# A change to a kernel

A Trainium2 kernel in Tile. Each change is traced through the code before it is run; then its result is given, and at the end why.

## The inputs

From the reference program:

~~~python
D_MODEL = 1024
BATCH = 1
SEQ = 256
DEPTH = 2
HEAD_DIM = 64
A_HEADS = 8
A_KV_HEADS = 2
A_GROUP = A_HEADS // A_KV_HEADS
A_WINDOW = 128
A_BLOCK = 128
A_BAND_BLOCKS = 3
B_HEADS = 8
GRID_W = 64
B_MAX_ROWS = 8
B_WIN_C = 16
B_QBLOCK_C = 16
B_KBAND_C = 32
FFN_HIDDEN = -(-8 * D_MODEL // (3 * 256)) * 256
ROPE_THETA = 10000.0
EPS = 1e-6
NEG = -1e30
A_Q_W = A_HEADS * HEAD_DIM
A_KV_W = A_KV_HEADS * HEAD_DIM
B_W = B_HEADS * HEAD_DIM
IN_WIDTHS = [A_Q_W, A_KV_W, A_KV_W, B_W, B_W, B_W, D_MODEL, D_MODEL]
IN_COLS = sum(IN_WIDTHS)
IN_SPLITS = np.cumsum(IN_WIDTHS)[:-1].tolist()
N_HEADS_A = 8
HEAD_DIM_A = 64
D_A = N_HEADS_A * HEAD_DIM_A
ATTN_PATTERNS = ((128, 1), (512, 4), (2048, 16))
ATTN_BLOCK = 128
NUM_BUCKETS = 32
MAX_DISTANCE = 2048
N_HEADS_M = 4
HEAD_DIM_M = 128
D_M = N_HEADS_M * HEAD_DIM_M
CONV_K = 4
MLSTM_CHUNK = 128
P_IN = 3 * D_A + 2 * D_M
D_FF = 2816
N_EXPERTS = 8
TOP_K = 2
D_FF_E = 3584
N_DENSE = (DEPTH + 1) // 2
N_MOE = DEPTH // 2
def setup_inputs(seed=0):
    out = dict(first_inputs(seed))
    for name, value in second_inputs(seed + 1).items():
        if name != "x":
            out[name + "_2"] = value
    return out
def setup_inputs(seed=0):
    import zlib
    import numpy as np
    out = dict(_drawn_inputs(seed))
    spreads = {}
    factors = {'attn_norm_g': 7.415,
     'q_norm_a': 8.0,
     'k_norm_a': 8.0,
     'sink_a': 8.0,
     'q_norm_b': 8.0,
     'k_norm_b': 8.0,
     'rel_bias_b': 2.836,
     'rel_bias_2': 3.507,
     'b_gate_2': 8.0,
     'conv_b_2': 8.0,
     'm_norm_g_2': 25.453,
     'router_b_2': 8.0}
    for name, (base, spread) in spreads.items():
        noise = np.random.default_rng([zlib.crc32(name.encode()), seed]).standard_normal(out[name].shape)
        drawn = base * np.exp(spread * noise) if base else spread * noise
        out[name] = __import__('jax').numpy.asarray(drawn.astype(out[name].dtype))
    for name, factor in factors.items():
        out[name] = (out[name] * factor).astype(out[name].dtype)
    return out
~~~

## The kernel

This version passes the check below. Parts that the changes do not touch are left out, as marked.

~~~python
import contextlib
import math
import numpy as np
import concourse.bass as bass
import concourse.tile as tile
from concourse import mybir
F32 = mybir.dt.float32
F32R = mybir.dt.float32r
I32 = mybir.dt.int32
BF16 = mybir.dt.bfloat16
AF = mybir.ActivationFunctionType
ALU = mybir.AluOpType
AX = mybir.AxisListType
S, D, NL, FF, FE, NE = 256, 1024, 2, 2816, 3584, 8
NEG = -1e30
ALPHA = (2.0 * NL) ** 0.25
TWO_PI = 2.0 * math.pi
MAGIC = 12582912.0
_BUFS = {
    "raw": 4, "wh": 5, "wl": 5, "s2": 24, "bc": 2, "tiny": 40, "mm": 4, "ax": 4,
    "taps": 2, "bif": 2, "stats": 2, "rms": 4,
}
_AHEAD = 3
_START = 1
_SEG = [6, 4, 4]
_RANK = [0, 4, 1, 5, 2, 6, 3, 7]
_SMALL = 64
_ROOMS = [_SMALL if r > 3 else 128 for r in _RANK]
_QUADS = 2
_LEAD = 4
_BESIDE = 1
_APART = 4
_WAIT = {"m15": 4, "m16": 2, "x0": 4, "t": 13, "r": 31, "g": 3, "g0": 7, "h": 3, "h2": 2, "y": 3, "p": 2, "a0": 4, "a1": 0, "a2": 2, "q": 9, "k": 6, "b": 11, "s0": 0, "s1": 2, "s2": 5, "s3": 4, "s2x": 4, "s3x": 3, "o": 2, "mix": 3, "u": 5, "x": 3, "n0": 4, "n1": 1, "m0": 4, "m1": 1, "m2": 1, "m3": 0, "m4": 0, "m5": 2, "m6": 3, "m7": 3, "m8": 1, "m9": 4, "m10": 0, "m11": 3, "m12": 0, "m13": 7, "m14": 5}
_THEN = ["0", "1", "2", "3"] + ["raw"] * _BUFS["raw"] + ["xT"]
_CYCLES = [["0", "1", "2", "3", "s2a", "s2b", "s2c"] + _THEN[4:], _THEN]
# ... lines 36 to 42 left out
_WIDE = 8192
_COLS = {}
def _constants():
# ... lines 46 to 48 left out
    early["inv"] = np.tile((10000.0 ** (-np.arange(32, dtype=np.float64) / 32))[None, :], (128, 1))
# ... lines 50 to 58 left out
    cols["iota"] = np.tile(p[None, :] + 1.0, (128, 1))
    cols["fold"] = (p[:, None] % 8 == np.arange(8)[None, :]).astype(float)
    cols["rev8"] = np.tile((8.0 - np.arange(8))[None, :], (128, 1))
    cols["iota2"] = np.tile(p[None, :] % _SMALL + 1.0, (128, 1))
    cols["index8"] = np.tile(np.arange(8.0)[None, :], (128, 1))
    cols["tie8"] = np.tile(np.where(np.arange(8) == 0, 1000.0, -np.arange(8) / 16.0)[None, :], (128, 1))
    cols["rank8"] = np.tile(np.array(_RANK, float)[None, :], (128, 1))
    got = []
    for group, where in ((cols, False), (early, True)):
        at = 0
# ... lines 69 to 73 left out
_CST, _EARLY = _constants()
def _multiplicity():
    p = np.arange(128)[:, None]
    dist = np.concatenate([p - np.arange(128)[None, :], p + 128 - np.arange(256)[None, :]], axis=1)
    c = (
        ((dist >= 0) & (dist <= 128)).astype(int)
        + ((dist >= 0) & (dist <= 512) & (dist % 4 == 0))
        + ((dist >= 0) & (dist <= 2048) & (dist % 16 == 0))
    )
    return np.where(c > 0, np.log(np.maximum(c, 1)), NEG).astype(np.float32)
class _Nothing:
    shape = (128, 1)
    def __getattr__(self, name):
        return self
    def __call__(self, *a, **k):
        return self
    def __getitem__(self, i):
        return self
    def __enter__(self):
        return self
    def __exit__(self, *a):
        return None
    def __gt__(self, o):
        return self
class Weights:
    def __init__(self):
        self.pieces, self.parts = [], []
        self.size = {}
    def add(self, blocks, w, e, raw):
        name = "wpre" if e is None else "wexp"
        per, sub = 2048 // w, 1024 // w
        for i in range(0, len(blocks), per):
            part = blocks[i : i + per]
            n = len(part)
            key = (name, e)
            at = self.size.get(key, 0)
            self.size[key] = at + 128 * n * w
            for j in range(0, n, sub):
                self.parts.append((len(self.pieces), j, min(sub, n - j), raw))
            self.pieces.append((name, e, at, n, w, part))
class Stream:
# ... lines 115 to 118 left out
        self.done, self.held, self.lead, self.free = -1, True, _AHEAD, set()
        self.slots, last, used = [], {}, {}
# ... lines 121 to 134 left out
    def room(self, a, n, w):
        k = self.k
        if a == "raw":
            return [k.tl(k.ring, "raw", [128, n, w])], n
        if a[:2] == "s2":
            return [k.s2(1, 512) for _ in range(n)], 1
        if a == "xT":
            raw = k.tl(k.keep, "xTl", [128, 8, S], F32R).bitcast(F32)
            return [raw.rearrange("p a b -> p (a b)")[:, : n * w].rearrange("p (n w) -> p n w", w=w)], n
        at = 2048 * int(a)
        return [k.wide[:, at : at + n * w].rearrange("p (n w) -> p n w", w=w)], n
    def load(self, upto):
        k = self.k
        while self.loaded < len(self.order.pieces) and (self.loaded < upto if upto else self.slots[self.loaded][1] <= self.done):
# ... lines 149 to 159 left out
            for i, raw in enumerate(tiles):
                step = per if 0 < self.loaded < len(self.order.pieces) - 1 else 1024 // w
                for j in range(0, per, step):
                    k.nc.sync.dma_start(raw[:, j : j + step], src[:, per * i + j : per * i + j + step])
                    if k.between is not None:
                        k.between()
# ... lines 166 to 168 left out
    def ahead(self, upto):
# ... lines 170 to 172 left out
        while self.split < min(upto, len(parts)):
# ... lines 174 to 183 left out
            for i in range(0, m, step):
                h, l = wh[:, i : i + step], wl[:, i : i + step]
                raw = tiles[(j + i) // per][:, (j + i) % per : (j + i) % per + step]
                nc.scalar.copy(h, raw)
                nc.vector.tensor_tensor(l, raw, h.bitcast(F32), op=ALU.subtract)
            self.ready[self.split] = [(wh[:, i], wl[:, i]) for i in range(m)]
            self.split += 1
            if self.split == len(parts) or parts[self.split][0] != p:
                self.gone(p)
    def gone(self, p):
        del self.raw[p]
        self.free.add(p)
        while self.done + 1 in self.free:
            self.done += 1
        self.load(0)
    def next(self):
        self.used += 1
        self.ahead(max(self.used, min(self.used + self.lead, self.over + _BUFS["wh"])))
        return self.ready.pop(self.used - 1)
    def release(self):
        p, _, _, plain = self.order.parts[self.over]
        self.over += 1
        if plain and (self.over == len(self.order.parts) or self.order.parts[self.over][0] != p):
            self.gone(p)
        self.ahead(min(self.used + self.lead, self.over + _BUFS["wh"]))
class Transposed:
    def __init__(self, k, make):
        self.k, self.make = k, make
        self.tiles = None
        self.gens, self.r, self.rh = {}, [None, None], [None, None]
    def parts(self):
        if self.tiles is None:
            k = self.k
            self.tiles = [k.tl(k.keep, tag, [128, 8, S], F32R) for tag in ("xTh", "xTl")]
        return self.tiles
    def feed(self, t, n):
        self.gens[t, n] = None
        self.gens[t, n] = self.k.go(self.make(t, n, self))
    def cut(self, t, n, src):
        hi, lo = (a[:, 4 * n : 4 * n + 4, 128 * t : 128 * t + 128] for a in self.parts())
        self.k.split_T(lambda i: src[:, 128 * i : 128 * i + 128], 4, hi, lo)
    def all(self):
        self.k.finish(*self.gens.values())
    def __call__(self, t, k):
        self.k.finish(self.gens[t, k // 4])
        hi, lo = self.parts()
        return hi[:, k, 128 * t : 128 * t + 128], lo[:, k, 128 * t : 128 * t + 128]
class Kernel:
    def __init__(self, tc, io, upto="all", orders=None):
        self.tc, self.nc, self.io = tc, tc.nc, io
# ... lines 234 to 245 left out
    def tl(self, pool, tag, shape, dt=F32):
        self.uid += 1
        if self.dry:
            return _Nothing()
        return pool.tile(list(shape), dt, tag=tag, name=f"{tag}_{self.uid}", bufs=_BUFS.get(tag, 1))
    def s2(self, *shape, dt=F32):
        return self.tl(self.work, "s2", [128, *shape], dt)
    def row(self, *shape):
        return self.tl(self.work, "bc", [128, *shape])
    def tiny(self, *shape):
        return self.tl(self.small, "tiny", [128, *shape])
    def ax(self, *shape):
        return self.tl(self.psum, "ax", [128, *shape])
    def mm(self, *shape):
        return self.tl(self.psum, "mm", [128, *shape])
    def c(self, name):
        a, b, early = _COLS[name]
        return self.early[:, a:b] if early else self.cst[:, a:b]
    def w(self, name, i=0):
        at, n = _ROOM[name]
        return self.wide[:, at + n * i : at + n * i + n]
    def bcast_row(self, dst, src, queue=None):
        (queue or self.nc.gpsimd).dma_start(dst, src.partition_broadcast(128))
    def go(self, gen):
        self.side.append(gen)
        self.step(gen)
        return gen
    def step(self, gen):
        try:
            next(gen)
        except StopIteration:
            self.side.remove(gen)
    def tick(self):
        self.ticks += 1
        for g in list(self.side):
            if g in self.side:
                self.step(g)
    def wait(self, name):
        for _ in range(_WAIT[name]):
            yield
    def until(self, *gens):
        while any(g in self.side for g in gens):
            yield
    def finish(self, *gens):
        for g in gens:
            while g in self.side:
                self.tick()
    def begin(self, blocks, w=512, e=None, raw=False):
        if self.dry:
            self.order.add(blocks, w, e, raw)
    def parts(self, n, w=512):
        sub = 1024 // w
        for j in range(0, n, sub):
            m = min(sub, n - j)
            yield j, ([(_Nothing(), _Nothing())] * m if self.dry else self.stream.next())
    def used(self):
        if not self.dry:
            self.stream.release()
    def mac(self, out, x, w, first, last):
        nc = self.nc
        (xh, xl), (wh, wl) = x, w
        nc.tensor.matmul(out, xh, wh, start=first, stop=False)
        nc.tensor.matmul(out, xh, wl, start=False, stop=False)
        nc.tensor.matmul(out, xl, wh, start=False, stop=last)
# ... lines 310 to 313 left out
        def part(t, j, blocks):
            if out[t] is None:
                out[t] = self.mm(w)
            for i, b in enumerate(blocks):
                k = j + i
                self.mac(out[t], lhs(t, k), b, k == 0, k == nk - 1)
            if j + len(blocks) == nk:
                done(t, out[t])
            self.tick()
# ... lines 323 to 325 left out
        for _ in range(inner):
# ... lines 327 to 358 left out
    def evac(self, dst, src):
        nc = self.nc
        self.ev += 1
        if self.ev % 2:
            nc.scalar.copy(dst, src)
        else:
            nc.vector.tensor_copy(dst, src)
    def rstd(self, ss, shape, scale, eps):
        nc = self.nc
        r = self.tiny(*shape)
        mh = self.mhalf
        nc.vector.tensor_scalar(r, ss, scale, eps, op0=ALU.mult, op1=ALU.add)
        nc.gpsimd.tensor_tensor(r, r, mh.to_broadcast([128, *shape]), op=ALU.pow)
        return r
    def split_T(self, src, n, hi, lo, scale=None):
        nc = self.nc
        ps = self.ax(n, 128)
        for i in range(n):
            nc.tensor.transpose(ps[:, i], src(i), self.c("ident"))
        if scale is None:
            nc.scalar.copy(hi, ps)
            nc.vector.tensor_tensor(lo, ps, hi.bitcast(F32), op=ALU.subtract)
        else:
            nc.scalar.activation(hi, ps, AF.Copy, scale=scale)
            nc.vector.scalar_tensor_tensor(lo, ps, scale, hi.bitcast(F32), op0=ALU.mult, op1=ALU.subtract)
    def to_T(self, src, n, *dst):
        nc = self.nc
        ps = self.ax(n, 128)
        for i in range(n):
            nc.tensor.transpose(ps[:, i], src(i), self.c("ident"))
        m = n // len(dst)
        for i, d in enumerate(dst):
            self.evac(d, ps[:, m * i : m * i + m, 0 : d.shape[-1]])
    def plain(self, t, n, xT):
        z = slice(512 * n, 512 * n + 512)
        yield from self.wait("p")
        xT.cut(t, n, self.x[t][:, z])
# ... lines 396 to 415 left out
    def normed(self, g, b, routed=False):
        st = [self.tiny(2, 6) for _ in range(2)]
        def f(t, n, xT):
            nc = self.nc
            V = nc.vector
            x = self.x[t]
            V.bn_stats(st[t][:, n], x[:, 512 * n : 512 * n + 512])
            if n == 0:
                yield from self.until_set(xT.gens, (t, 1))
                yield from self.until(xT.gens[t, 1])
                return
            mv = self.tiny(2)
            V.bn_aggr(mv, st[t])
            r = self.rstd(mv[:, 1:2], (1,), 1.0, 1e-5)
            Z = [slice(512 * i, 512 * i + 512) for i in range(2)]
            for z in Z:
                V.scalar_tensor_tensor(x[:, z], x[:, z], mv[:, 0:1], g[:, z], op0=ALU.subtract, op1=ALU.mult)
            for z in Z:
                V.scalar_tensor_tensor(x[:, z], x[:, z], r, b[:, z], op0=ALU.mult, op1=ALU.add)
# ... lines 435 to 442 left out
    def until_set(self, d, key):
        while key not in d:
            yield
    def rope_tables(self):
        nc = self.nc
        pos = self.tiny(2)
        V = nc.gpsimd
        V.tensor_copy(pos, self.pos)
        ang, n, nh, nl, t0 = [self.s2(2, 32) for _ in range(5)]
        def less(a, v):
            V.tensor_scalar(t0, a, v, None, op0=ALU.mult)
            V.tensor_tensor(ang, ang, t0, op=ALU.subtract)
        for t in range(2):
            V.tensor_scalar(ang[:, t], self.c("inv"), pos[:, t : t + 1], None, op0=ALU.mult)
        V.tensor_scalar(n, ang, 1.0 / TWO_PI, MAGIC, op0=ALU.mult, op1=ALU.add)
        V.tensor_scalar(n, n, MAGIC, None, op0=ALU.subtract)
        V.tensor_scalar(nh, n, 1.0 / 4096, MAGIC, op0=ALU.mult, op1=ALU.add)
        V.tensor_scalar(nh, nh, MAGIC, 4096.0, op0=ALU.subtract, op1=ALU.mult)
        V.tensor_tensor(nl, n, nh, op=ALU.subtract)
        rest, parts = TWO_PI, []
        for _ in range(4):
# ... lines 464 to 471 left out
        V.tensor_scalar(n, ang, 1.0 / TWO_PI, MAGIC, op0=ALU.mult, op1=ALU.add)
        V.tensor_scalar(n, n, MAGIC, None, op0=ALU.subtract)
        for v in parts:
            less(n, v)
# ... lines 476 to 487 left out
    def rope_gains(self, g, scale, i):
        V = self.nc.vector
        gc, gs = (self.w("gain", 2 * i + j).rearrange("p (t c) -> p t c", t=2) for j in range(2))
        for half in range(2):
            a = slice(32 * half, 32 * half + 32)
            b = slice(32 - 32 * half, 64 - 32 * half)
            ga = g[:, None, a].to_broadcast([128, 2, 32])
            gb = g[:, None, b].to_broadcast([128, 2, 32])
            V.scalar_tensor_tensor(gc[:, :, a], self.cos, scale, ga, op0=ALU.mult, op1=ALU.mult)
            V.scalar_tensor_tensor(gs[:, :, a], self.sin if half else self.nsin, scale, gb, op0=ALU.mult, op1=ALU.mult)
        return gc, gs
    def head_norm(self, ps, nh, scale):
        nc = self.nc
        v = ps.rearrange("p (h d) -> p h d", d=64)
        q = self.s2(nh, 64)
        ss = self.tiny(nh)
        nc.scalar.activation(q, v, AF.Square, scale=scale)
        nc.vector.reduce_sum(ss, q, axis=AX.X)
        r = self.rstd(ss, (nh,), 1.0 / 64, 1e-6)
        for _ in range(5):
            yield
        nc.vector.scalar_tensor_tensor(q, v, scale, r[:, :, None].to_broadcast([128, nh, 64]), op0=ALU.mult, op1=ALU.mult)
        return q
    def rope(self, qn, nh, gains, t, out):
        V = self.nc.vector
        gc, gs = gains
        sw = self.s2(nh, 64)
        V.tensor_tensor(
            sw.rearrange("p h (two d) -> p h two d", two=2),
            qn.rearrange("p h (two d) -> p h two d", two=2)[:, :, ::-1, :],
            gs[:, t].rearrange("p (two d) -> p two d", two=2)[:, None].to_broadcast([128, nh, 2, 32]),
            op=ALU.mult,
        )
        V.tensor_tensor(qn, qn, gc[:, t, None].to_broadcast([128, nh, 64]), op=ALU.mult)
        V.tensor_tensor(out, qn, sw, op=ALU.add)
    def scores(self, t, h0, q, k, nk):
        ps = [self.ax(2, nk) for _ in range(2)]
        for i in range(2):
            for a in range(2):
                h = h0 + 2 * i + a
                self.nc.tensor.matmul(ps[a][:, i], q(t, h), k(h, nk), start=True, stop=True)
        return ps
    def softmax_quad(self, t, h0, q, k, v, bias, nk, sink, hi, lo, beside):
        nc = self.nc
        V = nc.vector
        nt = nk // 128
        ps = self.scores(t, h0, q, k, nk)
        P = [self.s2(2, nk) for _ in range(2)]
# ... lines 536 to 546 left out
        if sink is not None:
            es = self.tiny(2, 2)
            V.tensor_tensor(es, sink[:, h0 : h0 + 4].rearrange("p (i a) -> p a i", a=2), mx, op=ALU.subtract)
        yield from self.wait("s1")
        for a in range(2):
# ... lines 552 to 560 left out
        PT = []
# ... lines 562 to 577 left out
        nc.scalar.copy(hi[:, z], po)
        V.tensor_tensor(lo[:, z], po, hi[:, z].bitcast(F32), op=ALU.subtract)
    def attention(self, name, deps, q, k, v, bias, nk, sink, y, beside=None, turn=None):
        yield from self.until(*deps())
# ... lines 582 to 585 left out
        live = []
# ... lines 587 to 619 left out
            def hidden(j, t, ps):
                u = self.s2(2, 256)
                if xT.r[t] is None:
                    nc.scalar.activation(u[:, 0], ps[:, 0:256], AF.Silu)
                    nc.vector.tensor_tensor(u[:, 1], ps[:, 256:512], u[:, 0], op=ALU.mult)
                else:
                    nc.scalar.activation(u[:, 0], ps[:, 0:256], AF.Silu, scale=xT.r[t])
                    nc.vector.scalar_tensor_tensor(u[:, 1], ps[:, 256:512], xT.r[t], u[:, 0], op0=ALU.mult, op1=ALU.mult)
                yield from self.wait("u")
                d = self.s2(4, 128, dt=F32R)
                self.split_T(lambda i: u[:, 1, 128 * i : 128 * i + 128], 2, d[:, 0:2], d[:, 2:4])
                uT[j, t] = d
            gens = {}
            def start(j):
                return lambda t, ps: gens.__setitem__((j, t), self.go(hidden(j, t, ps)))
# ... lines 635 to 637 left out
            def lhs(t, k):
                j = done + k // 2
                self.finish(gens[j, t])
                d = uT[j, t]
                return d[:, k % 2], d[:, 2 + k % 2]
            last = done + seg == nj
            for n in range(2):
                def add(t, ps):
                    xs = x[t][:, 512 * n : 512 * n + 512]
                    if done == 0 and first != 1.0:
                        nc.vector.scalar_tensor_tensor(xs, xs, first, ps, op0=ALU.mult, op1=ALU.add)
                    else:
                        nc.vector.tensor_tensor(xs, xs, ps, op=ALU.add)
                    if last:
                        nxt.feed(t, n)
                self.project(lhs, 2 * seg, [(da, di, 512 * n, 512)], add, k0=2 * done, outer=4 if last and n else 0)
            done += seg
    def branches(self, G, which, l):
        V = self.nc.vector
        for br, (wait, y, arr, side) in enumerate(which):
            def lhs(t, k):
                self.finish(wait)
                return y[t][0][:, k], y[t][1][:, k]
            for n in range(2):
                def gated(t, ps):
                    self.finish(*self.late)
                    z = D * side + 512 * n
                    g = G[t][:, z : z + 512]
                    V.scalar_tensor_tensor(g, g, 1.0, ps, op0=ALU.add, op1=ALU.mult)
                    if br:
                        V.tensor_tensor(G[t][:, 512 * n : 512 * n + 512], G[t][:, 512 * n : 512 * n + 512], G[t][:, D + 512 * n : D + 512 * n + 512], op=ALU.add)
                        self.mixed[t, n] = self.go(self.mix(G, t, n))
                self.project(lhs, 4, [(arr, (l,), 512 * n, 512)], gated, outer=2 if br else 0)
    def mix(self, G, t, n):
        yield from self.wait("mix")
        hi, lo = self.s2(4, 128, dt=F32R), self.s2(4, 128, dt=F32R)
        self.split_T(lambda i: G[t][:, 512 * n + 128 * i : 512 * n + 128 * i + 128], 4, hi, lo, scale=0.5)
        self.mixed_T[t, n] = hi, lo
    def mixed_lhs(self, t, k):
        self.finish(self.mixed[t, k // 4])
        hi, lo = self.mixed_T[t, k // 4]
        return hi[:, k % 4], lo[:, k % 4]
    def heads_g(self, l):
        hg = self.w("heads", l)
        self.bcast_row(hg, self.io["heads_g"][l], self.nc.sync)
        return hg
    def first_block(self, l, xT, nxt, heads):
        nc = self.nc
        V = nc.vector
        io = self.io
# ... lines 688 to 695 left out
        G = [self.tl(self.keep, f"gate{t}", [128, 2 * D]) for t in range(2)]
        W = lambda c0, n: [("w_in", (l,), c0, n)]
# ... lines 698 to 701 left out
        def head_gains():
            for _ in range(4):
                yield
            yield from self.until(self.tables)
            gains["q"] = self.rope_gains(hg[:, 0:64], 0.125, 0)
            yield
            gains["k"] = self.rope_gains(hg[:, 64:128], 1.0, 1)
            V.tensor_scalar(gqb, hg[:, 128:192], 0.125, None, op0=ALU.mult)
        ready = self.go(head_gains())
        def prep_q(t, ps):
            qn = yield from self.head_norm(ps, 8, xT.r[t])
            yield from self.until(ready)
            yield
            self.rope(qn, 8, gains["q"], t, qn)
            yield from self.wait("q")
            d = self.s2(4, 128)
            f = qn.rearrange("p h d -> p (h d)")
            self.to_T(lambda i: f[:, 128 * i : 128 * i + 128], 4, d)
            qT[t] = d
        def prep_k(t, ps):
            nc.scalar.activation(va[:, t], ps[:, 128:256], AF.Copy, scale=xT.r[t])
            kn = yield from self.head_norm(ps[:, 0:128], 2, xT.r[t])
            yield
            kd = self.s2(2, 2, 64)
            self.rope(kn, 2, gains["k"], t, kd[:, :, 0])
            V.tensor_copy(kd[:, :, 1], kd[:, :, 0])
            yield from self.wait("k")
            f = kd.rearrange("p h two d -> p h (two d)")
            self.to_T(lambda i: f[:, i], 2, kT[:, :, 128 * t : 128 * t + 128])
        later = lambda f: lambda t, ps: prep.append(self.go(f(t, ps)))
        def keep_v(t, ps):
            vb[t] = self.s2(512)
            nc.scalar.activation(vb[t], ps, AF.Copy, scale=xT.r[t])
# ... lines 735 to 744 left out
        A = self.go(self.attention(
# ... lines 746 to 752 left out
        def prep_b(put, gain):
            def f(t, ps):
                qn = yield from self.head_norm(ps, 8, xT.r[t])
                V.tensor_tensor(qn, qn, gain[:, None].to_broadcast([128, 8, 64]), op=ALU.mult)
                yield from self.wait("b")
                r = qn.rearrange("p h d -> p (h d)")
                self.to_T(lambda i: r[:, 128 * i : 128 * i + 128], 4, *put(t))
            return f
        def put_q(t):
            qT2[t] = self.s2(4, 128)
            return [qT2[t]]
        def put_k(t):
            for i in range(2):
                if i not in kT2:
                    kT2[i] = self.s2(2, S)
            return [kT2[i][:, :, 128 * t : 128 * t + 128] for i in range(2)]
# ... lines 769 to 772 left out
        B = self.go(self.attention(
# ... lines 774 to 780 left out
            def tanh(t, ps):
                nc.scalar.activation(G[t][:, 512 * j : 512 * j + 512], ps, AF.Tanh, scale=xT.rh[t])
# ... lines 783 to 789 left out
            def add(t, ps):
                xs = x[t][:, 512 * n : 512 * n + 512]
                V.tensor_tensor(xs, xs, ps, op=ALU.add)
                xT.feed(t, n)
            self.project(self.mixed_lhs, 8, [("w_out", (l,), 512 * n, 512)], add, outer=4 if n else 0)
        self.ffn(xT, (("w_gate", (l,), 0), ("w_up", (l,), 0)), ("w_down", (l,)), 1.0, nxt)
    def log_sigmoid(self, f, shape):
        nc = self.nc
        V = nc.vector
        e, z, q, p = [self.tiny(*shape) for _ in range(4)]
        V.tensor_scalar(e, f, -1.0, None, op0=ALU.mult)
        V.tensor_tensor(e, e, f, op=ALU.min)
        nc.scalar.activation(e, e, AF.Exp)
        yield
        V.tensor_scalar(z, e, 2.0, None, op0=ALU.add)
        V.reciprocal(z, z)
        V.tensor_tensor(z, z, e, op=ALU.mult)
        V.tensor_tensor(q, z, z, op=ALU.mult)
# ... lines 808 to 813 left out
        V.tensor_tensor(p, p, z, op=ALU.mult)
        V.tensor_scalar(e, f, 0.0, None, op0=ALU.min)
        V.tensor_tensor(e, e, p, op=ALU.subtract)
        yield
        return e
    def conv(self, ps, taps, h, xx, wait):
        nc = self.nc
        V = nc.vector
# ... lines 822 to 829 left out
        V.scalar_tensor_tensor(a, th, 1.0, a, op0=ALU.add, op1=ALU.mult)
        xx[h] = d
    def mlstm(self, l, deps, xx, thz, mg, bif, wif, out):
        nc = self.nc
        V, T = nc.vector, nc.tensor
# ... lines 835 to 896 left out
        V.tensor_copy(b, ps)
        V.tensor_tensor(r, gi, b[:, 0:2], op=ALU.subtract)
        nc.gpsimd.memset(mp[:, 0], 0.0)
        yield from self.wait("m5")
        C, ends = None, []
        for t in range(2):
            z = slice(128 * t, 128 * t + 128)
            mx = self.tiny(4)
            A, W = self.s2(4, 128), self.s2(4, 128)
# ... lines 906 to 918 left out
            for h in range(4):
                T.transpose(ps[:, h], mx[:, h : h + 1].to_broadcast([128, 128]), self.c("ident"))
            V.tensor_tensor(A, self.c("cmaskT")[:, None].to_broadcast([128, 4, 128]), ps, op=ALU.subtract)
            if t == 0:
                V.tensor_tensor(mp[:, 1], b[:, 2], ps[:, :, 127], op=ALU.add)
# ... lines 924 to 928 left out
            if t:
                iw = self.tiny(4)
                V.tensor_tensor(iw, mp[:, 1], mx, op=ALU.subtract)
                nc.scalar.activation(iw, iw, AF.Exp)
            yield from self.wait("m8")
# ... lines 934 to 942 left out
            if t == 0:
                V.tensor_tensor(kt, kt, A[:, :, 127:128].to_broadcast([128, 4, 128]), op=ALU.mult)
                yield from self.wait("m11")
                C = vv[:, 3]
# ... lines 947 to 961 left out
    def mlstm_out(self, t, num, em, thz, mg, out):
        nc = self.nc
        V = nc.vector
# ... lines 965 to 967 left out
        V.tensor_tensor(den, den, em, op=ALU.max)
        V.reciprocal(den, den)
        y = self.s2(4, 128)
        mv, st = self.tiny(4, 2), self.tl(self.small, "stats", [128, 4, 6])
        V.tensor_tensor(y, num[:, :, 0:128], den[:, :, None].to_broadcast([128, 4, 128]), op=ALU.mult)
        for h in range(4):
            V.bn_stats(st[:, h], y[:, h])
            V.bn_aggr(mv[:, h], st[:, h])
        rs = self.rstd(mv[:, :, 1], (4,), 1.0, 1e-5)
        yield from self.wait("m13")
        for h in range(4):
            V.tensor_scalar(y[:, h], y[:, h], mv[:, h, 0:1], rs[:, h : h + 1], op0=ALU.subtract, op1=ALU.mult)
        f = y.rearrange("p h d -> p (h d)")
        V.tensor_tensor(f, f, mg, op=ALU.mult)
        V.scalar_tensor_tensor(f, thz, 1.0, f, op0=ALU.add, op1=ALU.mult)
# ... lines 983 to 986 left out
    def ln_rows(self, l, i):
        g, b = self.row(D), self.row(D)
        self.bcast_row(g, self.io["ln_g"][l, i])
        self.bcast_row(b, self.io["ln_b"][l, i])
        return g, b
    def second_block(self, l, xT):
        nc, io = self.nc, self.io
        V = nc.vector
# ... lines 995 to 1006 left out
            lc = self.s2(384)
            nc.gpsimd.dma_start(lc, io["lc"])
            nc.gpsimd.tensor_tensor(self.bias2, self.bias2, lc[:, None].to_broadcast([128, 8, 384]), op=ALU.add)
        bias = self.bias2
        G = [self.tl(self.keep, f"gate{t}", [128, 2 * D]) for t in range(2)]
        xx, thz, convs, gates = {}, {}, [], []
        def conv(c, ps):
            for i in range(2):
                convs.append(self.go(self.conv(ps[:, i], taps[:, c + i], c + i, xx, None)))
        def tanh_z(t, ps):
            thz[t] = self.s2(512)
            nc.scalar.activation(thz[t], ps, AF.Tanh, scale=0.5)
        def keep_v(t, ps):
            va[t] = self.s2(512)
            self.evac(va[t], ps)
        qT, kT, va = {}, {}, {}
        self.project(xT, 8, [("w_in_2", (l,), 1024, 512)], keep_v, outer=4)
        self.project_T(xT, "w_in_2", l, 1536, conv)
        ym, ya = {}, {}
        M = self.go(self.mlstm(l, convs, xx, thz, mg, bif, wif, ym))
        def keep(dst, scale):
            def f(c, ps):
                d = self.s2(2, S)
                nc.scalar.activation(d, ps, AF.Copy, scale=scale)
                dst[c // 2] = d
            return f
        self.project_T(xT, "w_in_2", l, 0, keep(qT, 0.125))
        self.project_T(xT, "w_in_2", l, 512, keep(kT, 1.0))
        half = lambda h: slice(64 * (h % 2), 64 * (h % 2) + 64)
        pair = lambda h: (h // 4, h // 2 % 2)
        A = self.go(self.attention(
            "a2", lambda: [],
            lambda t, h: qT[h // 4][half(h), h // 2 % 2, 128 * t : 128 * t + 128],
            lambda h, nk: kT[h // 4][half(h), h // 2 % 2, 0:nk],
            lambda h, kt: va[kt][:, 64 * h : 64 * h + 64],
            lambda t, h: bias[:, h, 128 * t : 128 + 256 * t], lambda t: 128 * (t + 1), None, ya, M,
        ))
        self.project(xT, 8, [("w_in_2", (l,), 2048, 512)], tanh_z)
        for n in range(2):
            bg = self.row(D)
            self.bcast_row(bg, io["b_gate"][l, n])
            for j in range(2):
                def gate(t, ps, g, b):
                    V.tensor_tensor(g, ps, b, op=ALU.add)
                    yield
                    nc.scalar.activation(g, g, AF.Tanh, scale=0.5)
                at = D * n + 512 * j
                self.project(
                    xT, 8, [("w_gate_2", (l,), at, 512)],
                    lambda t, ps: gates.append(self.go(gate(t, ps, G[t][:, at : at + 512], bg[:, 512 * j : 512 * j + 512]))),
                )
        if l % 2:
            self.load_router()
        self.mixed, self.mixed_T = {}, {}
        self.late = gates
        self.branches(G, ((A, ya, "w_br_a_2", 0), (M, ym, "w_br_m_2", 1)), l)
        g, b = self.ln_rows(l, 0)
        xT = Transposed(self, self.normed(g, b, l % 2 == 1))
        for n in range(2):
            def add(t, ps):
                xs = x[t][:, 512 * n : 512 * n + 512]
                V.scalar_tensor_tensor(xs, xs, ALPHA, ps, op0=ALU.mult, op1=ALU.add)
                xT.feed(t, n)
            self.project(self.mixed_lhs, 8, [("w_o_2", (l,), 512 * n, 512)], add, outer=4 if n else 0)
        if l % 2 == 0:
            g, b = self.ln_rows(l, 1)
            nxt = Transposed(self, self.normed(g, b))
            self.ffn(xT, (("ffn_w13_2", (l // 2,), 0), ("ffn_w13_2", (l // 2,), FF)), ("ffn_w2_2", (l // 2,)), ALPHA, nxt)
            return nxt
        if self.upto == "pre":
            xT.all()
            for t in range(2):
                nc.sync.dma_start(io["out"][128 * t : 128 * t + 128], x[t])
            return
        self.moe(xT, l)
    def last_norm(self, st, g, b):
        nc = self.nc
        V = nc.vector
        mv, r = [], []
        for t in range(2):
            mv.append(self.tiny(2))
            V.bn_aggr(mv[t], st[t])
            r.append(self.rstd(mv[t][:, 1:2], (1,), 1.0, 1e-5))
        Z = [slice(512 * n, 512 * n + 512) for n in range(2)]
        for t in range(2):
            x = self.x[t]
            for z in Z:
                V.scalar_tensor_tensor(x[:, z], x[:, z], mv[t][:, 0:1], g[:, z], op0=ALU.subtract, op1=ALU.mult)
            for z in Z:
                V.scalar_tensor_tensor(x[:, z], x[:, z], r[t], b[:, z], op0=ALU.mult, op1=ALU.add)
                nc.sync.dma_start(self.io["out"][128 * t : 128 * t + 128, z], x[:, z])
    def load_router(self):
        nc, io = self.nc, self.io
        V = nc.vector
        rw = self.s2(8, 8)
        nc.gpsimd.dma_start(rw, io["router_w"])
        rs = self.tl(self.small, "r_w", [128, 8, 16], F32R)
        nc.scalar.copy(rs[:, :, 0:8], rw)
        V.tensor_tensor(rs[:, :, 8:16], rw, rs[:, :, 0:8].bitcast(F32), op=ALU.subtract)
        rb = self.tl(self.small, "r_b", [16, 1])
        nc.gpsimd.dma_start(rb, io["router_b"])
        self.router = rs, rb
        self.counts = self.tl(self.small, "r_c", [128, 256], BF16)
        nc.gpsimd.tensor_copy(self.counts[:, 0:128], self.c("supper"))
        nc.gpsimd.tensor_copy(self.counts[:, 128:256], self.c("ones"))
    def routed(self, xT):
        nc = self.nc
        T = nc.tensor
        rs, rb = self.router
        ps = self.ax(2, 128)[0:16]
        for i, a in enumerate(xT.parts()):
            for k in range(8):
                T.matmul(ps.rearrange("p t c -> p (t c)"), rs[:, k], a[:, k], start=i == k == 0, stop=i == 1 and k == 7)
        both = self.s2(2, 128)[0:16]
        nc.vector.tensor_scalar(both, ps, rb, None, op0=ALU.add)
        self.logits = self.ax(2, 8)
        for t in range(2):
            T.matmul(self.logits[:, t], both[:, t], self.c("fold")[0:16], start=t == 0, stop=True, skip_group_check=True)
    def split_x(self, t):
        nc = self.nc
        if t == 0:
            self.xh = self.tl(self.keep, "gate0", [128, 2, D], F32R)
            self.xl = self.tl(self.keep, "gate1", [128, 2, D], F32R)
        nc.scalar.copy(self.xh[:, t], self.x[t])
        nc.vector.tensor_tensor(self.xl[:, t], self.x[t], self.xh[:, t].bitcast(F32), op=ALU.subtract)
    def route(self):
        nc = self.nc
        V, T = nc.vector, nc.tensor
        bc = [128, 2, 8]
        rev = self.c("rev8")[:, None].to_broadcast(bc)
        def top(L):
            v, at, oh = self.tiny(2), self.tiny(2), self.tiny(2, 8)
            V.reduce_max(v, L, axis=AX.X)
            V.tensor_tensor(oh, L, v[:, :, None].to_broadcast(bc), op=ALU.is_equal)
            V.tensor_tensor(oh, oh, rev, op=ALU.mult)
            V.reduce_max(at, oh, axis=AX.X)
            V.tensor_tensor(oh, oh, at[:, :, None].to_broadcast(bc), op=ALU.is_equal)
            return v, oh
        keep = lambda n, dt=F32: self.tl(self.small, n, [128, 2, 8], dt)
        gate, sel, key = keep("r_gate"), keep("r_sel", BF16), keep("r_key")
        L = self.tiny(2, 8)
        v1, o1 = top(self.logits)
        V.scalar_tensor_tensor(L, o1, -3e38, self.logits, op0=ALU.mult, op1=ALU.add)
        v2, o2 = top(L)
        V.tensor_tensor(sel, o1, o2, op=ALU.add)
        ps = self.ax(3, 8)
        before, ones = self.counts[:, 0:128], self.counts[:, 128:256]
        T.matmul(ps[:, 0], before, sel[:, 0], start=True, stop=True)
        T.matmul(ps[:, 1], ones, sel[:, 0], start=True, stop=False)
        T.matmul(ps[:, 1], before, sel[:, 1], start=False, stop=True)
        V.scalar_tensor_tensor(key, ps[:, 0:2], 1.0, sel, op0=ALU.add, op1=ALU.mult)
        self.gate, self.key = gate, key
        self.most = self.tl(self.small, "r_most", [128, 1], I32)
        self.which = self.tl(self.small, "r_which", [128, 8], I32)
        self.rooms = self.tl(self.small, "r_rooms", [128, 8])
        self.gates, self.keys = keep("r_gates"), keep("r_keys")
        def rest():
            for _ in range(14):
                yield
            e, w = self.tiny(2), self.tiny(2)
            V.tensor_tensor(e, v2, v1, op=ALU.subtract)
            nc.scalar.activation(e, e, AF.Exp)
            V.tensor_scalar(w, e, 1.0, None, op0=ALU.add)
            V.reciprocal(w, w)
            V.tensor_tensor(e, e, w, op=ALU.mult)
            V.tensor_tensor(o1, o1, w[:, :, None].to_broadcast(bc), op=ALU.mult)
# ... lines 1173 to 1184 left out
            V.tensor_scalar(self.rooms, self.rooms, 128.0, None, op0=ALU.add)
            V.tensor_tensor(over, ps, self.rooms, op=ALU.subtract)
            V.reduce_max(most, over, axis=AX.X)
            V.tensor_scalar(most, most, 256.0, None, op0=ALU.add)
# ... lines 1189 to 1207 left out
    def place(self, i):
        if i not in self.places:
            self.places[i] = self.nc.values_load(
                self.which[0:1, i : i + 1], engines=(mybir.EngineType.SP,), min_val=0, max_val=NE - 1
            )
        return self.places[i]
    def gather(self, key, got, room=128):
        nc = self.nc
        V, T = nc.vector, nc.tensor
# ... lines 1217 to 1219 left out
        yield from self.wait("g0")
        rows = []
        for n in range(2):
            ps = self.ax(512)
            z = slice(512 * n, 512 * n + 512)
            i = 0
            for t in range(2):
                for src in (self.xh, self.xl):
                    T.matmul(ps, oh[:, t], src[:, t, z], start=i == 0, stop=i == 3)
                    i += 1
            rows.append(self.s2(512))
            self.evac(rows[n], ps)
            yield
        if room == 128:
# ... lines 1234 to 1238 left out
        for n in range(2):
            yield from self.wait("g")
            z = slice(4 * n, 4 * n + 4)
            src = lambda i: rows[n][:, 128 * i : 128 * i + 128]
            if room == 128:
                self.split_T(src, 4, both[:, 0, z], both[:, 1, z])
# ... lines 1245 to 1251 left out
    def expert(self, e, got, gate, added, room=128, final=False):
        nc = self.nc
        V, T = nc.vector, nc.tensor
# ... lines 1255 to 1258 left out
        many = room == 128
# ... lines 1260 to 1280 left out
        def hidden(j, ps):
            u = self.s2(2, 256)
            nc.scalar.activation(u[:, 0], ps[:, 0:256], AF.Silu)
            V.tensor_tensor(u[:, 1], ps[:, 256:512], u[:, 0], op=ALU.mult)
            yield from self.wait("h")
            d = self.s2(2, 2, 128, dt=F32R)
            self.split_T(lambda i: u[:, 1, 128 * i : 128 * i + 128], 2, d[:, 0], d[:, 1])
            hT[j] = d
        def scatter(ps, rows):
            yh, yl = self.s2(512, dt=F32R), self.s2(512, dt=F32R)
            nc.scalar.copy(yh, ps)
            V.tensor_tensor(yl, ps, yh.bitcast(F32), op=ALU.subtract)
            yield from self.wait("y")
            for t in range(2):
                for n, z in rows:
                    ps = self.ax(512)
                    kw = {} if many else dict(tile_position=(z.start, 0))
# ... lines 1298 to 1353 left out
                        gens[j] = self.go((hidden if many else hidden_few)(j, ps))
                    self.tick()
                    self.used()
            if many:
                self.free = end
            if final and end:
                total["gen"] = self.go(weighted())
            if y is None:
                y = [self.mm(512) for _ in range(2)] if many else self.ax(512)
            self.begin([(128 * k, [("exp_w2_2", (0,), 512 * n, 512)]) for k in range(2 * done, 2 * (done + seg)) for n in range(2)], e=e, raw=not many)
            for k0, blocks in self.parts(4 * seg):
                for i, b in enumerate(blocks):
                    k, n = 2 * done + (k0 + i) // 2, (k0 + i) % 2
                    self.finish(gens[k // 2 if many else k // 2 | 1])
                    h = hT[k // 2]
                    if many:
                        self.mac(y[n], (h[:, 0, k % 2], h[:, 1, k % 2]), b, k == 0, k == nk - 1)
                    else:
                        z = 64 * n
                        T.matmul(y[z : z + 64], h[:, k % 2], b, start=k == 0, stop=k == nk - 1, tile_position=(0, z))
                if k == nk - 1 and n:
                    if final:
                        gens["y"] = [self.go(scatter_last(y))]
                    elif many:
                        gens["y"] = [self.go(scatter(y[i], [(i, slice(0, 128))])) for i in range(2)]
                    else:
                        gens["y"] = [self.go(scatter(y, [(i, slice(64 * i, 64 * i + 64)) for i in range(2)]))]
                self.tick()
                self.used()
            done += seg
            yield gens.get("y")
    def moe(self, xT, l):
        nc, tc = self.nc, self.tc
        V = nc.vector
        xT.all()
        rest = self.route()
        rows = self.ln_rows(l, 1)
        col = lambda a, e: a[:, :, e : e + 1]
        got = {}
        def gather(*which):
            for e in which:
                if e:
                    yield from self.until(rest)
                yield from self.gather(col(self.keys if e else self.key, e), got[e][1], _ROOMS[e])
        def gathers(*which):
            which = [e for e in which if e < NE]
            gen = gather(*which)
            for e in which:
                got[e] = gen, []
            self.go(gen)
        self.free = True
        gathers(0)
        self.go(rest)
        gathers(1)
        if not self.dry:
            self.stream.held, self.stream.lead = False, _BUFS["wh"]
            self.stream.load(0)
            self.stream.ahead(self.stream.used + self.stream.lead)
            self.stream.lead = _LEAD
        st = [self.tl(self.small, f"r_st{t}", [128, 2, 6]) for t in range(2)]
        last = []
        for e in range(0, NE, 2):
            end = e + 2 == NE
            added = lambda t, n, x: V.bn_stats(st[t][:, n], x)
            first = self.expert(e, got[e], col(self.gates if e else self.gate, e), None, _ROOMS[e])
            second = self.expert(e + 1, got[e + 1], col(self.gates, e + 1), added, _ROOMS[e + 1], end)
            for i in range(len(_SEG)):
                last = next(first)
                if i + 1 == len(_SEG):
                    gathers(e + 2, e + 3)
                    if end:
                        over = nc.values_load(self.most[0:1, 0:1], min_val=0, max_val=2 * S)
                next(second)
            self.finish(*last)
        self.finish(*self.side)
        with tc.If(over > 256):
            V.tensor_tensor(self.key, self.key, self.rooms[:, None, :].to_broadcast([128, 2, 8]), op=ALU.subtract)
            with tc.For_i(0, NE) as e, self.again(e):
                got = []
                self.free = True
                gen = self.go(self.gather(col(self.key, 0), got))
                for last in self.expert(-1, (gen, got), col(self.gate, 0), None):
                    pass
                self.finish(*last)
                for a in (self.key, self.gate):
                    spare = self.tiny(2, 8)
                    V.tensor_copy(spare, a)
                    V.tensor_copy(a[:, :, 0:7], spare[:, :, 1:8])
            for t in range(2):
                for n in range(2):
                    V.bn_stats(st[t][:, n], self.x[t][:, 512 * n : 512 * n + 512])
        self.last_norm(st, *rows)
    @contextlib.contextmanager
    def again(self, e):
        before = self.order, self.stream
        self.order = self.orders[1]
        self.stream = None if self.dry else Stream(self, self.order, e)
        yield
        self.order, self.stream = before
    def run(self):
        nc, tc, io = self.nc, self.tc, self.io
        with tc.tile_pool(name="keep", bufs=1) as self.keep, tc.tile_pool(name="ring", bufs=1) as self.ring, \
             tc.tile_pool(name="work", bufs=1) as self.work, tc.tile_pool(name="small", bufs=1) as self.small, \
             tc.tile_pool(name="psum", bufs=4, space=bass.MemoryType.PSUM) as self.psum, tc.manual_schedule():
            self.pos = self.tl(self.small, "posi", [128, 2], I32)
            nc.gpsimd.dma_start(self.pos, io["pos"])
            self.wide = self.tl(self.work, "wide", [128, _WIDE])
            self.early = self.w("early")
            self.x = [self.tl(self.keep, f"x{t}", [128, D]) for t in range(2)]
            self.cst = self.tl(self.keep, "cst", [128, _CST.shape[1]])
            g = self.row(D)
            x = io["x"]
            z = [slice(512 * n, 512 * n + 512) for n in range(2)]
            nc.sync.dma_start(self.x[0][:, z[0]], x[0:128, z[0]])
            nc.sync.dma_start(self.cst[:, 0:128], io["cst"][:, 0:128])
            self.between = lambda: self.bcast_row(g[:, z[0]], io["attn_g"][0, z[0]], nc.sync)
            if not self.dry:
                self.stream.load(1)
            nc.sync.dma_start(self.x[0][:, z[1]], x[0:128, z[1]])
            self.bcast_row(g[:, z[1]], io["attn_g"][0, z[1]], nc.sync)
            nc.sync.dma_start(self.x[1], x[128:256])
            if not self.dry:
                self.stream.load(3)
            nc.sync.dma_start(self.early, io["early"])
            nc.sync.dma_start(self.cst[:, 128:], io["cst"][:, 128:])
            heads = [self.heads_g(l) for l in range(NL)]
            self.mhalf = self.tl(self.small, "mhalf", [128, 1])
            nc.gpsimd.memset(self.mhalf, -0.5)
            xT = Transposed(self, self.scaled(g, "x0"))
            xT.feed(0, 0)
            xT.all()
            if not self.dry:
                self.stream.ahead(1)
            xT.feed(0, 1)
            if not self.dry:
                self.stream.lead = _START
                self.stream.ahead(2)
            for n in range(2):
                xT.feed(1, n)
            self.tables = self.go(self.rope_tables())
            for l in range(NL):
                if l + 1 < NL:
                    g = self.row(D)
                    self.bcast_row(g, io["attn_g"][l + 1])
                    nxt = Transposed(self, self.scaled(g))
                else:
                    nxt = Transposed(self, self.plain)
                self.first_block(l, xT, nxt, heads[l])
                xT = nxt
                if self.upto == f"a{l}":
                    xT.all()
                    for t in range(2):
                        nc.sync.dma_start(io["out"][128 * t : 128 * t + 128], self.x[t])
                    return
            for l in range(NL):
                xT = self.second_block(l, xT)
            self.finish(*self.side)
def _bias_b(rb):
    p = np.arange(128)
    rl, qc = p // 64, p % 64
    j = np.arange(6)[None, :, None]
    kc = np.arange(64)[None, None, :]
    dr = j + 5 - rl[:, None, None]
    dc = kc - qc[:, None, None] + 15
    cs = np.clip(qc - 8, 0, 48)[:, None, None]
    valid = (kc >= cs) & (kc < cs + 16) & (j >= 0)
    n = rb.shape[2] * rb.shape[3]
    at = np.where(valid, dr * rb.shape[3] + np.clip(dc, 0, 30), n)
# ... lines 1522 to 1524 left out
def _bias_d(rb):
    p = np.arange(128)[:, None]
    dist = np.concatenate([p - np.arange(128)[None, :], p + 128 - np.arange(256)[None, :]], axis=1)
    d = np.maximum(dist, 0)
    far = np.log(np.maximum(d, 16).astype(np.float32) / np.float32(16)) / np.float32(math.log(128)) * np.float32(16)
    bucket = np.where(d < 16, d, np.minimum(16 + far.astype(np.int32), 31))
    return rb[bucket].transpose(0, 2, 1)
# ... lines 1532 to 1553 left out
_PRE = ("w_in", "w_proj_a", "w_proj_b", "w_out", "w_gate", "w_up", "w_down",
        "w_in_2", "w_gate_2", "w_br_a_2", "w_br_m_2", "w_o_2", "ffn_w13_2", "ffn_w2_2")
def _pack(out, order, inp, name, e):
    for n, at_e, at, nb, w, part in order.pieces:
        if (n, at_e) != (name, e):
            continue
        rows = []
        for k0, cols in part:
            rows.append(np.concatenate([inp[r[0]][r[1]][k0 : k0 + 128, r[2] : r[2] + r[3]] for r in cols], axis=1))
        block = np.concatenate(rows, axis=1)
        out[at : at + block.size] = block.reshape(-1)
def build(inp, upto="all"):
    import concourse.bacc as bacc
    nc = bacc.Bacc("TRN2", target_bir_lowering=False, num_devices=1)
    arrays = _small(inp)
    io = {k: nc.dram_tensor(f"in_{k}", v.shape, mybir.dt.from_np(v.dtype), kind="ExternalInput").ap() for k, v in arrays.items()}
    sizes = {"wpre": (sum(int(np.prod(inp[k].shape)) for k in _PRE),), "wexp": (NE, 3 * D * FE)}
    for k, shape in sizes.items():
        io[k] = nc.dram_tensor(f"in_{k}", shape, F32, kind="ExternalInput").ap()
    io["out"] = nc.dram_tensor("out_0_dram", (S, D), F32, kind="ExternalOutput").ap()
    dry = Kernel(_Nothing(), {k: _Nothing() for k in io}, upto)
    dry.run()
    with tile.TileContext(nc) as tc:
        Kernel(tc, io, upto, dry.orders).run()
    arrays["wpre"] = np.zeros(sizes["wpre"], np.float32)
    arrays["wexp"] = np.zeros(sizes["wexp"], np.float32)
    _pack(arrays["wpre"], dry.orders[0], inp, "wpre", None)
    for e in range(NE):
        _pack(arrays["wexp"][e], dry.orders[0], {n: inp[n][:, e] for n in ("exp_w13_2", "exp_w2_2")}, "wexp", 0)
    return nc, {f"in_{k}": v for k, v in arrays.items()}
def kernel(**inputs):
    from concourse.bass_utils import run_bass_kernel_spmd
    nc, arrays = build({k: np.asarray(v) for k, v in inputs.items()})
    r = run_bass_kernel_spmd(nc, [arrays], core_ids=[0])
    return r.results[0]["out_0_dram"].reshape(1, S, D)
~~~

## The check

Each version is built for the chip and then run in the instruction-level simulator with its race detector on. The run must end, and the outputs must be finite and agree with the reference within bounds. A version can fail by a data race, a semaphore race, a deadlock, NaN or inf, wrong values, a read of memory that it has not written, or a refusal by the build. The simulator fills memory that was never written with NaN and refuses most reads of bytes that still belong to an earlier tile. Tile gives a tile its slot at its first write; tiles of one tag take their slots in the order in which the code first writes them, while other ready work may be reordered; a deadlock over slots is found when the kernel is built.

## Change 1, to the kernel above

~~~diff
--- before.py
+++ after.py
@@ -1079,7 +1079,7 @@
                 nc.sync.dma_start(io["out"][128 * t : 128 * t + 128], x[t])
             return
         self.moe(xT, l)
-    def last_norm(self, st, g, b):
+    def last_norm(self, st, g, b, out):
         nc = self.nc
         V = nc.vector
         mv, r = [], []
@@ -1090,11 +1090,11 @@
         Z = [slice(512 * n, 512 * n + 512) for n in range(2)]
         for t in range(2):
             x = self.x[t]
-            for z in Z:
-                V.scalar_tensor_tensor(x[:, z], x[:, z], mv[t][:, 0:1], g[:, z], op0=ALU.subtract, op1=ALU.mult)
-            for z in Z:
-                V.scalar_tensor_tensor(x[:, z], x[:, z], r[t], b[:, z], op0=ALU.mult, op1=ALU.add)
-                nc.sync.dma_start(self.io["out"][128 * t : 128 * t + 128, z], x[:, z])
+            for z, y in zip(Z, out[t]):
+                V.scalar_tensor_tensor(y, x[:, z], mv[t][:, 0:1], g[:, z], op0=ALU.subtract, op1=ALU.mult)
+            for z, y in zip(Z, out[t]):
+                V.scalar_tensor_tensor(y, y, r[t], b[:, z], op0=ALU.mult, op1=ALU.add)
+                nc.sync.dma_start(self.io["out"][128 * t : 128 * t + 128, z], y)
     def load_router(self):
         nc, io = self.nc, self.io
         V = nc.vector
@@ -1426,6 +1426,8 @@
                 next(second)
             self.finish(*last)
         self.finish(*self.side)
+        out = [[self.s2(512) for _ in range(2)] for _ in range(2)]
+        self.last_norm(st, *rows, out)
         with tc.If(over > 256):
             V.tensor_tensor(self.key, self.key, self.rooms[:, None, :].to_broadcast([128, 2, 8]), op=ALU.subtract)
             with tc.For_i(0, NE) as e, self.again(e):
@@ -1442,7 +1444,7 @@
             for t in range(2):
                 for n in range(2):
                     V.bn_stats(st[t][:, n], self.x[t][:, 512 * n : 512 * n + 512])
-        self.last_norm(st, *rows)
+            self.last_norm(st, *rows, [[self.x[t][:, 512 * n : 512 * n + 512] for n in range(2)] for t in range(2)])
     @contextlib.contextmanager
     def again(self, e):
         before = self.order, self.stream
~~~

### Trace

1. The diff, hunk by hunk.
 - `last_norm` gains a parameter `out`, a 2 by 2 list of [128, 512] views.
 - Its first operation writes `y` instead of `x[:, z]`. Its second works in place on `y`, and the output DMA on the sync queue reads `y`.
 - `moe` creates four `self.s2(512)` tiles (tag "s2", 24 slots) after `self.finish(*self.side)` and calls `last_norm` before `tc.If(over > 256)`.
 - The call after the If goes. A second call, writing into slices of `self.x[t]`, stands at the end of the If body.
 - No PSUM tag changes.

2. Names and shapes. `rows` is the pair from `self.ln_rows(l, 1)`, so `self.last_norm(st, *rows, out)` binds g, b and out.
 - `Z` has two slices of 512 and `out[t]` has two entries, so the zips run twice for each t: t=0 with columns 0:512 and 512:1024, then t=1 likewise.
 - `y` is [128, 512], as are `x[:, z]`, `g[:, z]` and the DRAM slice `128 * t : 128 * t + 128, z`.
 - In the dry pass `self.s2` gives `_Nothing`, which answers indexing and calls. `out` is still a real list, so `zip` works there, and `over > 256` uses `__gt__`. Names and shapes are consistent in both passes.

3. Is each `y` written before it is read? Trip t=0: `scalar_tensor_tensor(y, x[:, z], mv[t][:, 0:1], g[:, z], ...)` fills all 512 columns of both tiles. Only then does `scalar_tensor_tensor(y, y, r[t], b[:, z], ...)` read them. Trip t=1 does the same with the other two tiles.
 - The two operations on one tile have another VectorE instruction between them, and Tile adds the dependency besides. The DMA reads `y` after the second operation, a tracked RAW on a pool tile.
 - In place, input and output are the same elements, not a shifted overlap. All operands are fp32 in SBUF starting at partition 0, so neither the PSUM limits nor the quadrant hazard applies.

4. Are the statistics ready at the earlier position? `added` issues `V.bn_stats(st[t][:, n], x)` and is passed to the second expert of each pair. The bodies of `scatter_last` and `weighted`, which handle the final one, are left out.
 - `self.finish(*last)` and then `self.finish(*self.side)` exhaust every generator before the new call, so every write to x and st has been issued.
 - In the old code with the If not taken, nothing touched x or st between that point and `last_norm`. The inputs at the new position are therefore the same bytes. `bn_aggr` follows them as a tracked dependency.

5. Does the first call damage what the fallback needs? The fallback accumulates experts onto `self.x[t]`, and its last lines recompute `V.bn_stats(st[t][:, n], self.x[t]...)`.
 - With the earlier call in place on x the sums would be normalized too early. Here it writes only `y`, so x keeps the unnormalized residual.
 - g and b are only read. `st` is overwritten in the If after the first `bn_aggr` read it; that is a WAR on the same engine and a tracked tile. The second call then normalizes x in place with the new statistics, which is the old arithmetic. A taken branch keeps its values.

6. Slots. Could four more "s2" tiles wait for ever? `_BUFS["s2"]` is 24 and each new tile is 512 fp32, no larger than the `s2(1, 512)` tiles already used, so the slots do not grow.
 - At the new call every generator using s2 has finished, and the main weight stream is consumed. Earlier holders have their last accessors already in program order. First writes come in creation order: t0/z0, t0/z1, t1/z0, t1/z1.
 - Inside the If the gather and expert tiles may need these four slots again. Their release depends on the output DMAs, which are issued on SP before the If and wait on nothing later. No cycle closes.
 - "bc" has 2 buffers, both held by g and b. No printed line of the If body asks for a row; parts of `gather` and `expert` are unseen. The old code read g and b after the If too, so they lived at least as long.
 - "tiny" has 40. Each call takes two `mv` and two `r`, and their accessors end inside that call.

7. New instructions around control flow. `rstd` issues `nc.gpsimd.tensor_tensor` with `pow` on `r` after a VectorE write; operands are SBUF tiles, so GpSimd is legal. `self.mhalf` is set in `run` long before, in a bufs=1 slot of its own tag.
 - `over` is loaded before either call. No printed line between that load and the If writes it, so the branch condition is unchanged.
 - Four output DMAs can be pending when the If starts. Does that leave an unordered access? Their sources are the `y` tiles, and reuse of those slots waits for their completion through Tile's release. They do not read x, so the fallback's writes to x need no wait on them.

8. DRAM written twice. With the branch taken, `io["out"]` gets the first call's four transfers and then the If's four, over the same rows and columns. The Trainium skill warns, on its DMA page, that two DMAs are not ordered by sharing a queue or engine; a completion semaphore is needed.
 - Between the two sets stands `tc.For_i(0, NE)`, eight trips, whose back edge drains all engines, runs all-engine barriers and resets semaphores. Much separates the sets in time, and whether Tile also adds a wait for this DRAM tensor is not printed.
 - When the branch is not taken, only the first set runs and each of the four regions is written once. Whether it is taken depends on `most`, whose lines in `rest` are partly left out. Rooms are 128 for four ranked experts and 64 for the others, against 512 assignments in all. This stays a possibility on one path, not an established race.

9. Weighing. No printed line shows a wrong value, an unwritten read, a slot cycle or an illegal operand. The riskiest new access is the second write of `io["out"]` within the If. On the path that skips the If it never happens; on the other, the For_i barriers and Tile's tracking stand between the two sets. Behind it ranks the reuse of the four s2 slots, closed by their release after the DMAs. The forecast is a pass, with a data race on the output as the remaining risk.

Verdict before the run: it passes the check (chance of passing: 82 in 100).

### Result

The version passed the check.

## Why change 1 passed

A near version deadlocked:

~~~text
DeadlockException: Deadlock detected!
Tile s2_3705_17628 (needed by I-17616, BassTileLoopBlock from kernel.py::1433) is waiting for a slot of tag 's2' of pool 'work' (bufs=24); only 4 of that tag's slots are held (by s2_3697_17588, s2_3698_17589, s2_3699_17590, s2_3700_17591), but this control-flow block can't start until as many are free as its body uses.
If the tiles on a line above must be live at the same time, raise bufs= for their tag or give some of them another tag.
  line 1588, in kernel: nc, arrays = build({k: np.asarray(v) for k, v in inputs.items()})
  line 1578, in build: with tile.TileContext(nc) as tc:
~~~

From that version to this one:

~~~diff
--- before.py
+++ after.py
@@ -1445,5 +1445,5 @@
                 for n in range(2):
                     V.bn_stats(st[t][:, n], self.x[t][:, 512 * n : 512 * n + 512])
-            self.last_norm(st, *rows, out)
+            self.last_norm(st, *rows, [[self.x[t][:, 512 * n : 512 * n + 512] for n in range(2)] for t in range(2)])
     @contextlib.contextmanager
     def again(self, e):
~~~

The place most likely to break was the four `s2` tiles made just before `with tc.If(over > 256):`. The call in the If decides how long they live. Here it writes into `self.x[t][:, 512 * n : 512 * n + 512]`, so the last accessors of the four tiles are the operations and output DMAs of the first `last_norm`, before the If. Their slots can then be free when the `For_i` block starts.

The near version differs only in that call: it passed `out`. The tiles were then written and stored again after the loop, so their last accessor lay behind it. The message fits: the block needing `s2_3705_17628` could not start until as many `s2` slots were free as its body uses, while four, `s2_3697_17588` to `s2_3700_17591`, were held. Those four consecutive names are likely the tiles of `out`. With 24 slots, four held leave 20 free, so the body needs more than 20. The loop waited for tiles whose release lay behind the loop.

The rule comes from the message: a control-flow block cannot start while tiles that it does not use hold slots that its body needs. Reusing `out` after this loop keeps its four slots held across it, and the build refused that. The build found this deadlock, so it gave no program to run.

On a chip. No chip run of this version is shown, and a pass in the simulator leaves that open.

The trace in hindsight. Step 6 decided it: it asked about the four slots "Inside the If" and closed the question with "Their release depends on the output DMAs, which are issued on SP before the If and wait on nothing later." That is the real protection. The step did not know that the loop block claims all its body's slots at once, and step 9 put the risk second, behind the double write of `io["out"]`. 

Parts of step 6 rested on the left-out bodies of `gather` and `expert`, step 4 on those of `scatter_last` and `weighted`, step 8 on those of `rest`. The pass settles the slot doubt for the build. Whether the run took the If is not shown, so the double store of step 8 stays open for that branch.

To carry over. When tiles are made before a Tile control-flow block that uses the same tag, find their last accessor: if it lies after the block and the block does not use them, subtract their slots from `bufs` and compare what is left with what the body uses.
